# A change to a kernel

A Trainium2 kernel in Tile. Each change is traced through the code before it is run; then its result is given, and at the end why.

## The inputs

From the reference program:

~~~python
D_MODEL = 1024
BATCH = 1
SEQ = 512
DEPTH = 1
CHUNK = 64
EPS = 1e-6
D_A = D_MODEL
CONV_A = 3
D_B = D_MODEL
LRU_HEADS = 16
LRU_BW = D_B // LRU_HEADS
CONV_B = 4
LRU_C = 8.0
D_C = D_MODEL
RWKV_HEAD = 64
RWKV_HEADS = D_C // RWKV_HEAD
R_W = 64
R_A = 64
R_V = 32
R_G = 128
LNX_EPS = RWKV_HEAD * 1e-5
D_FF = 4 * D_MODEL
N_BRANCH = 3
COLS_A = 3 * D_A
COLS_B = 2 * D_B
COLS_GATE = N_BRANCH * D_MODEL
COLS_C = 3 * D_C + R_W + R_A + R_G
N_IN = COLS_A + COLS_B + COLS_GATE + COLS_C
kernel_name = "hybrid_conv_rglru_rwkv7_block"
_drawn_inputs = setup_inputs
def setup_inputs(seed: int = 0) -> dict:
    key = jax.random.key(seed)
    ks = iter(jax.random.split(key, 48))
    L = DEPTH
    def nrm(shape, scale):
        return jax.random.normal(next(ks), shape, jnp.float32) * scale
    def uni(shape, lo, hi):
        return jax.random.uniform(next(ks), shape, jnp.float32, lo, hi)
    rad = uni((L, D_B), 0.9, 0.999)
    lru_a_param = jnp.log(jnp.expm1(-jnp.log(rad)))
    LV = max(L - 1, 0)
    return {
        "x": nrm((BATCH, SEQ, D_MODEL), 1.0),
        "norm1_g": 1.0 + nrm((L, D_MODEL), 0.05),
        "w_in": nrm((L, D_MODEL, N_IN), D_MODEL ** -0.5),
        "merge_b": nrm((L, COLS_GATE), 0.01),
        "conv_a_w": nrm((L, CONV_A, D_A), CONV_A ** -0.5),
        "lru_conv_w": nrm((L, CONV_B, D_B), CONV_B ** -0.5),
        "lru_conv_b": nrm((L, D_B), 0.01),
        "lru_wa": nrm((L, LRU_HEADS, LRU_BW, LRU_BW), LRU_BW ** -0.5),
        "lru_ba": nrm((L, D_B), 0.01),
        "lru_wi": nrm((L, LRU_HEADS, LRU_BW, LRU_BW), LRU_BW ** -0.5),
        "lru_bi": nrm((L, D_B), 0.01),
        "lru_a_param": lru_a_param,
        "rwkv_mu": uni((L, COLS_C), 0.0, 1.0),
        "rwkv_w0": uni((L, D_C), -6.0, 1.0),
        "rwkv_w2": nrm((L, R_W, D_C), 0.1 * R_W ** -0.5),
        "rwkv_a0": nrm((L, D_C), 0.1),
        "rwkv_a2": nrm((L, R_A, D_C), 0.1 * R_A ** -0.5),
        "rwkv_g2": nrm((L, R_G, D_C), R_G ** -0.5),
        "rwkv_kk": 0.85 + nrm((L, D_C), 0.05),
        "rwkv_ka": 1.0 + nrm((L, D_C), 0.05),
        "rwkv_rk": nrm((L, RWKV_HEADS, RWKV_HEAD), 0.1),
        "rwkv_lnx_g": 1.0 + nrm((L, D_C), 0.05),
        "rwkv_lnx_b": nrm((L, D_C), 0.01),
        "rwkv_v0": 1.0 + nrm((LV, D_C), 0.1),
        "rwkv_v1": nrm((LV, D_MODEL, R_V), D_MODEL ** -0.5),
        "rwkv_v2": nrm((LV, R_V, D_C), 0.1 * R_V ** -0.5),
        "w_out": nrm((L, D_MODEL, D_MODEL), D_MODEL ** -0.5),
        "norm2_g": 1.0 + nrm((L, D_MODEL), 0.05),
        "mlp_w1": nrm((L, D_MODEL, D_FF), D_MODEL ** -0.5),
        "mlp_w2": nrm((L, D_FF, D_MODEL), D_FF ** -0.5),
        "final_g": 1.0 + nrm((D_MODEL,), 0.05),
    }
def setup_inputs(seed=0):
    import zlib
    import numpy as np
    out = dict(_drawn_inputs(seed))
    spreads = {}
    factors = {'merge_b': 8.0,
     'lru_conv_b': 8.0,
     'lru_ba': 173.692,
     'lru_bi': 64.0,
     'rwkv_w2': 8.0,
     'rwkv_a0': 5.036,
     'rwkv_a2': 5.255,
     'rwkv_kk': 4.772,
     'rwkv_ka': 4.207,
     'rwkv_lnx_g': 4.028,
     'rwkv_lnx_b': 29.548}
    for name, (base, spread) in spreads.items():
        noise = np.random.default_rng([zlib.crc32(name.encode()), seed]).standard_normal(out[name].shape)
        drawn = base * np.exp(spread * noise) if base else spread * noise
        out[name] = __import__('jax').numpy.asarray(drawn.astype(out[name].dtype))
    for name, factor in factors.items():
        out[name] = (out[name] * factor).astype(out[name].dtype)
    return out
~~~

## The kernel

This version passes the check below. Parts that the changes do not touch are left out, as marked.

~~~python
from contextlib import ExitStack
import numpy as np
import concourse.bass as bass
import concourse.tile as tile
from concourse import mybir
from concourse._compat import with_exitstack
F32 = mybir.dt.float32
F32R = mybir.dt.float32r
I32 = mybir.dt.int32
AF = mybir.ActivationFunctionType
ALU = mybir.AluOpType
AX = mybir.AxisListType.X
PSUM = bass.MemoryType.PSUM
DRAM = bass.MemoryType.DRAM
P = 128
OFF, OFFS, OFFP = 160, 20, 30
CP, CPV, CPI, CPC, CPN = 150, 20, 0, 20, 5
HOT = 6000
N_LA, N_TT, NINV, NG_T, N_LOAD = 8, 1, 24, 4, 6
N_KRV = 22
FILL = {1: (4, 13, 5), 2: (36, 13, 5), 3: (4, 13, 5)}
R0, R1, R2, R3 = 0.85, 0.8, 0.85, 1.6
NWARM = 2
NL, AHEAD = 3, 4
NPAIR, NPS = 16, 8
S = 512
AL, ALM = 256, 2048
D = 1024
KT = 8
NG = 4
NC = 8
L = 64
FF = 4096
NF = FF // P
EPS = 1e-6
LNX_EPS = 64e-5
CW = 0.6065306597126334
GELU_C = 1.5957691216057308
RSQ = 1597463007.0
PAR_N = ["mu_k", "mu_r", "kk", "ka", "rk", "w0", "a0"]
PAR_Q = ["ba", "bi", "mga", "mgb", "mgc", "mu_v", "ca0", "ca1", "ca2", "lc0", "lc1", "lc2", "lc3",
         "lcb", "ap", "lg", "lb"]
PAR = PAR_N + PAR_Q + ["n1", "n2"]
PI = {n: i for i, n in enumerate(PAR)}
HEADS = tuple((x, h) for x in range(8) for h in (1, 0))
def perm_q(q):
    g, h = q // 2, q % 2
    return np.concatenate([np.arange(64) + 64 * (4 * g + 2 * jj + h) for jj in range(2)])
PERM = np.concatenate([perm_q(q) for q in range(8)])
C_B, C_C, C_X, C_XB, C_GB, C_GA = 0, 1024, 2048, 3072, 4096, 5120
C_R, C_K, C_V, C_LR = 8192, 9216, 10240, 11264
def chunk_plan():
    cols, names = [], {}
    def add(name, c):
        names[name] = len(cols)
        cols.append(c)
    nat = lambda base, j: base + np.arange(128) + 128 * j
    per = lambda base, q: base + perm_q(q)
    add(("lr", 0), C_LR + np.arange(128))
    add(("lr", 1), C_LR + 128 + np.arange(128))
    for g in range(NG):
        for jj in range(2):
            add(("k", 2 * g + jj), nat(C_K, 2 * g + jj))
            add(("r", 2 * g + jj), nat(C_R, 2 * g + jj))
        for h in range(2):
            add(("v", 2 * g + h), per(C_V, 2 * g + h))
    for q in range(8):
        for nm, base in (("c", C_C), ("x", C_X), ("b", C_B), ("ga", C_GA), ("xb", C_XB),
                         ("gb", C_GB), ("gatb", C_GA + 1024), ("gc", C_GA + 2048)):
            add((nm, q), per(base, q))
    return cols, names
COLS, CN = chunk_plan()
@with_exitstack
def block_kernel(ctx, tc, xt, win, par, mulr, sw, wout, w1, w2, fg, cst, eyes, out):
    nc = tc.nc
    v, ac, gp, pe, sy = nc.vector, nc.scalar, nc.gpsimd, nc.tensor, nc.sync
    def tt(o, a, b, op):
        return v.tensor_tensor(out=o, in0=a, in1=b, op=op)
    def stt(o, a, s, b, op0, op1):
        return v.scalar_tensor_tensor(out=o, in0=a, scalar=s, in1=b, op0=op0, op1=op1)
    def ts2(o, a, s1, s2, op0, op1):
        return v.tensor_scalar(out=o, in0=a, scalar1=s1, scalar2=s2, op0=op0, op1=op1)
    MUL, ADD, SUB, MAX = ALU.mult, ALU.add, ALU.subtract, ALU.max
    def f(t):
        return t.bitcast(F32)
    cp = ctx.enter_context(tc.tile_pool(name="cp", bufs=1))
    wp = ctx.enter_context(tc.tile_pool(name="wp", bufs=2))
    dp = ctx.enter_context(tc.tile_pool(name="dp", bufs=1, space=DRAM))
    ident = cp.tile([P, P], F32, name="ident")
    bd = cp.tile([P, P], F32R, name="bd")
    mask = cp.tile([P, P], F32, name="mask")
    part = cp.tile([P, len(PAR), KT], F32, name="part")
    mul = cp.tile([P, 2], F32, name="mul")
    epst = cp.tile([P, 1], F32, name="epst")
    x2d = dp.tile([4, P, D], F32, name="x2d")
    pv = lambda n, j: part[:, PI[n], j:j + 1]
    def load_w(src):
        with tc.high_priority(offset=OFF):
            w = new_w()
            sy.dma_start(w[0], src)
            split_w(w, slice(0, D))
            return w
    def new_w():
        return (wp.tile([P, D], F32, tag="raw", name="raw", bufs=2),
                wp.tile([P, D], F32R, tag="whi", name="whi", bufs=3, align_bytes=AL),
                wp.tile([P, D], F32R, tag="wlo", name="wlo", bufs=3, align_bytes=AL))
    def split_w(w, sl):
        raw, hi, lo = w
        ac.copy(hi[:, sl], raw[:, sl])
        tt(lo[:, sl], raw[:, sl], f(hi[:, sl]), SUB)
    def load_half(w, src, i):
        sl = slice(i * S, (i + 1) * S)
        sy.dma_start(w[0][:, sl], src[:, sl])
        split_w(w, sl)
    def wslice(w, kt):
        sl = slice(kt * P, (kt + 1) * P)
        return w[1][:, sl], w[2][:, sl]
    def split(pool, src, tag, rows=slice(0, P), bufs=None):
        th, tl = tag if type(tag) is tuple else (tag + "h", tag + "l")
        hi = pool.tile([P, S], F32R, tag=th, name=th, bufs=bufs)
        lo = pool.tile([P, S], F32R, tag=tl, name=tl, bufs=bufs)
        ac.copy(hi[rows], src)
        tt(lo[rows], src, f(hi[rows]), SUB)
        return hi, lo
    def mm3(ps, wh, wl, xh, xl, start=True, stop=True):
        pe.matmul(ps, wh, xh, start=start, stop=False)
        pe.matmul(ps, wh, xl, start=False, stop=False)
        pe.matmul(ps, wl, xh, start=False, stop=stop)
    def pin(n, mm):
        if not n:
            mm()
            return
        with tc.high_priority(offset=HOT):
            m = mm()
        if m is not None:
            tc.keep_in_program_order(m)
    def rsqrt(x, y, t):
        ts2(y.bitcast(I32), x.bitcast(I32), -0.5, RSQ, MUL, ADD)
        for _ in range(3):
            tt(t, x, y, MUL)
            stt(t, t, -0.5, y, MUL, MUL)
            stt(y, t, 1.5, y, ADD, MUL)
    def rsqrt_rows(pool, o, ps, low, scale=1.0):
        w = pool.tile([P, S], F32, tag="rqw", name="rqw")
        q = pool.tile([P, 3, 16], F32, tag="rqq", name="rqq")
        v.transpose(w, ps)
        wv = w.rearrange("p (b j) -> p b j", j=32)[:, :, 0]
        if scale == 1.0:
            v.tensor_scalar(out=q[:, 0], in0=wv, scalar1=low, scalar2=None, op0=MAX)
        else:
            ts2(q[:, 0], wv, scale, low, MUL, ADD)
        rsqrt(q[:, 0], q[:, 1], q[:, 2])
        v.transpose(o, q[:, 1].unsqueeze(2).to_broadcast([P, 16, 32]))
    ht_ctx = ExitStack()
    htp = ht_ctx.enter_context(tc.tile_pool(name="htp", bufs=1, side="right"))
    hh = htp.tile([P, KT, S], F32R, name="hh", align_bytes=AL)
    hl = htp.tile([P, KT, S], F32R, name="hl", align_bytes=AL)
    ps = ExitStack()
    pp = ps.enter_context(tc.tile_pool(name="pp", bufs=3, space=PSUM))
    pm = ps.enter_context(tc.tile_pool(name="pm", bufs=2, space=PSUM))
    pc = ps.enter_context(tc.tile_pool(name="pc", bufs=1, space=PSUM))
    pro_ctx = ExitStack()
    pro = pro_ctx.enter_context(tc.tile_pool(name="pro", bufs=1, side="right"))
    gr_ctx = ExitStack()
    sp = gr_ctx.enter_context(tc.tile_pool(name="sp", bufs=1))
    HT = S // 2
    def bv_tile(q, dt=F32):
        return sp.tile([P, S], dt, tag=f"bv{q}", name="bv" if dt == F32 else "ml", align_bytes=AL)
    BV = [None] * KT
    lgh, lgl = (sp.tile([P, S], F32R, name=n) for n in ("lgh", "lgl"))
    dv = sp.tile([P, 7, KT], F32, name="dv")
    PL = sp.tile([P, NG, 2, NC], F32, name="PL")
    p1_ctx = ExitStack()
    p1 = p1_ctx.enter_context(tc.tile_pool(name="p1", bufs=1))
    xT = p1.tile([P, KT, S], F32, tag="AXt", name="xT")
    xgh_ = [p1.tile([P, 4, S], F32R, tag=t, name="xgh") for t in ("BKT", "Z")]
    xgh = lambda kt: xgh_[kt // 4][:, kt % 4]
    xgl = pro.tile([P, KT, S], F32R, name="xgl", align_bytes=AL)
    rsb = pro.tile([P, S], F32, name="rsb")
    ones = pro.tile([P, P], F32, name="ones")
    zer = p1.tile([P, S], F32, tag="dg", name="zer")
    gp.memset(zer, 0.0)
    gp.memset(ones, 1.0)
    n1t = pro.tile([P, KT], F32, name="n1t")
# ... lines 185 to 196 left out
    one = cp.tile([P, 1], F32, name="one")
    gp.memset(one, 1.0)
    wu = pc.tile([P, S], F32, tag="pu", name="wu")
    for i in range(NWARM):
        pe.matmul(wu, ones, zer, start=True, stop=True)
    pst = pm.tile([P, S], F32, tag="pm", name="pst")
    warm = pro.tile([P, 1], F32, name="warm")
    ac.activation(warm, epst[:, 0:1], AF.Tanh)
    t_lr0 = pp.tile([P, S], F32, tag="pp", name="pp")
    sqp_ctx = ExitStack()
    sqp = sqp_ctx.enter_context(tc.tile_pool(name="sqp", bufs=1))
    for kt in range(KT):
        sq = (p1 if kt % 2 else sqp).tile([P, S], F32, tag=f"v{kt // 2 % 2}" if kt % 2 else f"sq{kt // 2}", name="sq")
        ac.activation(xgh(kt), xT[:, kt], AF.Copy, scale=n1t[:, kt:kt + 1])
        stt(xgl[:, kt], xT[:, kt], n1t[:, kt:kt + 1], f(xgh(kt)), MUL, SUB)
        with tc.high_priority(offset=OFFP):
            ac.activation(sq, xT[:, kt], AF.Square)
# ... lines 214 to 218 left out
    with tc.high_priority(offset=OFFP):
        rsqrt_rows(pro, rsb, pst, EPS, 1.0 / D)
    c0 = pro.tile([P, P], F32, name="c0")
# ... lines 222 to 226 left out
    def pro_scale():
        for kt in range(KT):
            tt(xT[:, kt], xT[:, kt], rsb, MUL)
            ac.activation(hh[:, kt], xT[:, kt], AF.Copy, scale=n1t[:, kt:kt + 1])
            stt(hl[:, kt], xT[:, kt], n1t[:, kt:kt + 1], f(hh[:, kt]), MUL, SUB)
        ac.copy(bd, c0)
    def proj_raw(w, t):
        for kt in range(KT):
            mm3(t, *wslice(w, kt), xgh(kt), xgl[:, kt], start=kt == 0, stop=kt == KT - 1)
    mpd = dp.tile([KT, P, S], F32, name="mpd")
    axd = dp.tile([NC, P, NG, 2, 4, L], F32, name="axd")
    bkd = dp.tile([NC, P, NG, 2, P], F32, name="bkd")
    rtd = dp.tile([NC, P, NG, 2, L], F32, name="rtd")
    ttd = dp.tile([L, NG, NC * 4, L], F32, name="ttd")
    vtd = dp.tile([NC, L, NG, 4, L], F32, name="vtd")
    lad = [dp.tile([P, 32, 32], F32, name=f"lad{p_}") for p_ in range(2)]
    odd = [dp.tile([L, 32, 32], F32, name=f"odd{p_}") for p_ in range(2)]
    smk = p1.tile([P, S], F32, name="smk")
    gp.memset(smk, 1.0)
    gp.memset(smk.rearrange("p (c t) -> p c t", c=NC)[:, :, 0:1], 0.0)
    def proj(name):
        w = load_w(win[CN[name]])
        t = pp.tile([P, S], F32, tag="pp", name="pp")
        for kt in range(KT):
            wh, wl = wslice(w, kt)
            mm3(t, wh, wl, hh[:, kt], hl[:, kt], start=kt == 0, stop=kt == KT - 1)
            if kt % 2 == 1 and kt < KT - 1:
                yield
        return t
    def drain(gen):
        for _ in gen:
            pass
    def shift(pt, mu, omu, o):
        ac.activation(o, pt, AF.Copy, scale=omu)
        stt(o[:, 1:], pt[:, 0:S - 1], mu, o[:, 1:], MUL, ADD)
    sqp_ctx.close()
    pk_ctx = ExitStack()
    pk = pk_ctx.enter_context(tc.tile_pool(name="pk", bufs=1))
    def W(tag, bufs=1):
        return wk.tile([P, S], F32, tag=tag, name=tag, bufs=bufs)
    def WP(tag, bufs=1):
        return pk.tile([P, S], F32, tag=tag, name=tag, bufs=bufs)
    def unscaled(t, tag):
        o = pro.tile([P, S], F32, tag=tag, name=tag)
        tt(o, t, rsb, MUL)
        return o
    t_lr1 = pp.tile([P, S], F32, tag="pp", name="pp")
    proj_raw(wlr[1], t_lr1)
    omul = p1.tile([P, 2], F32, name="omul")
    for i, (n, c) in enumerate((("mu_k", -1.0), ("mu_r", -1.0), ("ka", -0.5), ("mu_v", -1.0))):
        ts2(dv[:, i], part[:, PI[n]], c, 1.0, MUL, ADD)
    half = part[:, PI["w0"]:PI["mgc"] + 1]
    v.tensor_scalar(out=half, in0=half, scalar1=0.5, scalar2=None, op0=MUL)
    v.tensor_scalar(out=part[:, PI["ka"]], in0=part[:, PI["ka"]], scalar1=0.5, scalar2=None, op0=MUL)
# ... lines 281 to 286 left out
    t_k0 = pp.tile([P, S], F32, tag="pp", name="pp")
    proj_raw(load_w(win[CN[("k", 0)]]), t_k0)
    t_r0 = pc.tile([P, S], F32, tag="pS", name="r0")
    proj_raw(load_w(win[CN[("r", 0)]]), t_r0)
    ac.activation(lr[0:64], lr[0:64], AF.Tanh)
    lws = p1.tile([P, S], F32R, name="lws")
    las = p1.tile([P, S], F32R, name="las")
    ac.copy(lws[0:64], lr[0:64])
    tt(lws[64:128], lr[0:64], f(lws[0:64]), SUB)
    ac.copy(las[64:128], lr[64:128])
    tt(las[0:64], lr[64:128], f(las[64:128]), SUB)
    with tc.high_priority(offset=OFFS):
        pro_scale()
    lg = WP("rs")
    shift(unscaled(t_lr1, "us1"), mul[:, 1:2], omul[:, 1:2], lg)
    ac.activation(lg, lg, AF.Tanh, scale=0.5)
    ts2(lg, lg, 0.5, 0.5, MUL, ADD)
    ac.copy(lgh, lg)
    tt(lgl, lg, f(lgh), SUB)
    k0 = WP("ks")
    shift(unscaled(t_k0, "us0"), pv("mu_k", 0), dvp(OMK, 0), k0)
# ... lines 308 to 311 left out
    t0, t1, t2 = (p1.tile([P, KT], F32, name=f"spt{i}") for i in range(3))
# ... lines 313 to 327 left out
    def load_sw(pool, tag, j, a, n):
        raw = wp.tile([P, 2, P], F32, tag="swr", name="swr", bufs=2)
        sy.dma_start(raw[:, 0:n], sw[j, :, a:a + n])
        hi = pool.tile([P, n, P], F32R, tag=tag + "h", name=tag + "h", bufs=1)
        lo = pool.tile([P, n, P], F32R, tag=tag + "l", name=tag + "l", bufs=1)
        ac.copy(hi, raw[:, 0:n])
        m = tt(lo, raw[:, 0:n], f(hi), SUB)
        if tag == "swc":
            tc.keep_in_program_order(m)
        return hi, lo
    def c3(t):
        return t.rearrange("p (c t) -> p c t", c=NC)
    class G:
        pass
    def krv(g, G_):
        G_.AR = pk.tile([P, 2, NC, 2, L], F32, tag="AR", name="AR")
        G_.BK = pk.tile([P, 2, NC, 2, L], F32, tag="BK", name="BK")
        vs = [p1.tile([P, S], F32, tag=f"v{h}", name=f"v{h}") for h in range(2)]
        for jj in range(2):
# ... lines 347 to 361 left out
            pw = pm.tile([P, S], F32, tag="pm", name="pw")
            pe.matmul(pw, swh[:, 0], lws, start=True, stop=False)
            pe.matmul(pw, swl[:, 0], lws, start=False, stop=True)
            sig = WP("a1")
            ac.activation(sig, pw, AF.Tanh, bias=pv("w0", j), scale=0.5)
            ac.activation(sig, sig, AF.Identity, bias=one[:, 0:1])
            pa = pm.tile([P, S], F32, tag="pm", name="pa")
# ... lines 369 to 373 left out
            pn = pm.tile([P, S], F32, tag="pm", name="pn")
# ... lines 375 to 378 left out
            stt(kk, ks, pv("kk", j), kk, MUL, MUL)
            cum = WP("a2")
            v.tensor_tensor_scan(out=cum, data0=smk, data1=sig, initial=0.0, op0=MUL, op1=ADD)
            PP = pk.tile([P, NC, L + 1], F32, tag="PPt", name="PPt")
# ... lines 383 to 385 left out
            v.tensor_copy(PL[:, g, jj], PP[:, :, L])
            pinv = WP("a3")
            ac.activation(pinv, cum, AF.Exp, scale=0.5 * CW)
            stt(G_.AR[:, jj, :, 0], c3(kk), -1.0, PP[:, :, 0:L], MUL, MUL)
# ... lines 390 to 392 left out
            stt(G_.BK[:, jj, :, 0], c3(t_), 0.5, c3(pinv), MUL, MUL)
            kp = WP("a2")
            ac.activation(kp, av, AF.Identity, scale=pv("ka", j), bias=dvp(OKA, j))
            tt(kp, kp, ks, MUL)
# ... lines 397 to 399 left out
            for h in range(2):
                r = slice(64 * h, 64 * h + 64)
                stt(rk[h][64 * jj:64 * jj + 64], rs[r], part[r, PI["rk"], j:j + 1], kp[r], MUL, MUL)
        for jj in range(2):
# ... lines 404 to 406 left out
            gp.dma_start(rtd[:, :, g, jj].rearrange("c p t -> p c t"), G_.AR[:, jj, :, 1])
        rk = [split(pk, rk[h], ("a1", "a3") if h else "b") for h in range(2)]
        for h in range(2):
            q = 2 * g + h
# ... lines 411 to 413 left out
        for h in range(2):
            pb = pm.tile([P, S], F32, tag="pm", name="pb")
# ... lines 416 to 420 left out
        for b in range(2):
            pt = pm.tile([P, 2, 2, P], F32, tag="pm", name="pV")
# ... lines 423 to 425 left out
            vt = p1.tile([P, 2, 2, P], F32, tag="vt", name="vt", bufs=2)
            ac.copy(vt, pt)
            for i in range(2):
                c = 2 * (2 * b + i)
# ... lines 430 to 432 left out
    def four_banks(name):
        return [pc.tile([P, 4, P], F32, tag=t, name=name) for t in ("pu", "pS", "py")] + \
            [pm.tile([P, 4, P], F32, tag="pm", name=name)]
    def amat(g, G_):
        G_.AX = p1.tile([P, 2, NC, 4, L], F32, tag="AXt", name="AXt")
        for c4 in range(2):
            pts = four_banks("pA")
            for i in range(16):
                ci, jj, h = i // 4, 1 - i // 2 % 2, i % 2
                c = 4 * c4 + ci
                rows = slice(64 * h, 64 * h + 64)
                pin(True, lambda: pe.matmul(pts[2 * h + jj][:, ci], G_.BK[rows, jj, c], G_.AR[rows, jj, c],
                                 start=True, stop=True))
# ... lines 446 to 461 left out
        BKT = p1.tile([P, NC, 2, P], F32, tag="BKT", name="BKT")
        for c2, pt in enumerate(four_banks("pB")):
            for i in range(4):
                c, jj = 2 * c2 + i // 2, i % 2
                pin(c2 + i, lambda: pe.transpose(pt[:, i], G_.BK[:, jj, c].rearrange("p a t -> p (a t)"), ident))
            ac.copy(BKT[:, 2 * c2:2 * c2 + 2].rearrange("p c j t -> p (c j) t"), pt)
        gp.dma_start(bkd[:, :, g].rearrange("c p j x -> p c (j x)"), BKT.rearrange("p c j x -> p c (j x)"))
        yield
    def inverse(pr):
        Z = p1.tile([P, 2, 32, 32], F32, tag="Z", name="Z")
        la, xt = Z[:, 0], Z[:, 1]
        dg = p1.tile([P, 32, 32], F32, tag="dg", name="dg")
# ... lines 474 to 476 left out
        for _ in range(N_LA):
# ... lines 478 to 487 left out
        for _ in range(N_TT):
# ... lines 489 to 492 left out
        for _ in range(N_TT):
# ... lines 494 to 496 left out
        for gi in range(2):
            for b in range(2):
                r, t = 64 * b + 32 * gi, slice(32 * b, 32 * b + 32)
                gp.dma_start(ttd[t, 2 * pr + gi, :, t], TT[r:r + 32])
        for _ in range(NINV):
            yield CPI
        for half in range(2):
            pg = pm.tile([P, 16, 32], F32, tag="pm", name="pG")
            for n in range(32):
                i, gi = n // 2, n % 2
                l, r, o = 16 * half + i, slice(32 * gi, 32 * gi + 32), slice(64 + 32 * gi, 96 + 32 * gi)
                pin(n, lambda: pe.matmul(pg[o, i], od[r, l], d1[r, l], start=True, stop=True))
            ac.copy(gs[64:128, 16 * half:16 * half + 16], pg[64:128])
            yield
        for _ in range(NG_T):
            yield 0
        for half in range(2):
            pg = pm.tile([P, 16, 32], F32, tag="pm", name="pT")
            for n in range(32):
                i, gi = n // 2, n % 2
                l, r, o = 16 * half + i, slice(32 * gi, 32 * gi + 32), slice(64 + 32 * gi, 96 + 32 * gi)
                pin(n + half, lambda: pe.matmul(pg[r, i], gs[o, l], TT[o, l], start=True, stop=True))
            ac.copy(od[:, 16 * half:16 * half + 16], pg[0:64])
            yield
        for gi in range(2):
            gp.dma_start(ttd[0:32, 2 * pr + gi, :, 32:64], od[32 * gi:32 * gi + 32])
    C = {"St": None, "c": 0}
    def load_chunk(c):
        ax = C["ph2"].tile([P, NG, 2, 4, L], F32, tag="ax", name="ax", bufs=2)
        sv = C["ph2"].tile([P, NG, 4, L], F32, tag="sv", name="sv", bufs=2)
        tc_ = C["ph2"].tile([L, NG, 4, L], F32, tag="tc", name="tc", bufs=2)
        rt = C["ph2"].tile([P, 8, L], F32, tag="rt", name="rt", bufs=2)
        bk = C["ph2"].tile([P, 8, P], F32, tag="bk", name="bk", bufs=2)
# ... lines 530 to 540 left out
    def by_tile(t):
        return t.rearrange("p (g j) v -> p g j v", j=2)
    def chain():
        nxt = load_chunk(0)
        for _ in range(N_LOAD):
            yield CPC
        for c in range(NC):
# ... lines 548 to 551 left out
            pu = pc.tile([P, 8, L], F32, tag="pu", name="pu")
            rows = slice(64, 128) if St is None else slice(0, 128)
            if St is not None:
                v.tensor_copy(sv[0:64, :, 0:2], by_tile(St[0:64]))
                ac.copy(sv[0:64, :, 2:4], by_tile(St[64:128]))
            for n, (x, h) in enumerate(HEADS):
                g, e = x // 2, 2 * h + x % 2
                pin(n, lambda: pe.matmul(pu[64 * h:64 * h + 64, x], ax[rows, g, 0, e], sv[rows, g, e],
                                 start=True, stop=True))
            u0 = C["ph2"].tile([L, NG, 4, L], F32, tag="u0", name="u0")
            v.tensor_copy(u0[:, :, 0:2], by_tile(pu[0:64]))
            ac.copy(u0[:, :, 2:4], by_tile(pu[64:128]))
            py = pc.tile([P, 8, L], F32, tag="py", name="py")
            def out_mm(x, h, w, y, first, last, behind):
                pin(behind, lambda: pe.matmul(py[64 * h:64 * h + 64, x], w, y, start=first and x == 0, stop=last,
                                              skip_group_check=True))
            if St is not None:
                for x, h in HEADS:
                    r = slice(64 * h, 64 * h + 64)
                    out_mm(x, h, rt[r, x], St[r, x], True, False, True)
            yield CPC
# ... lines 573 to 575 left out
            v.tensor_copy(sv[0:64, :, 0:2], by_tile(pu[0:64]))
            ac.copy(sv[0:64, :, 2:4], by_tile(pu[64:128]))
            yield CPC
            Sn = None
            if c < NC - 1:
                pS = pc.tile([P, 8, L], F32, tag="pS", name="pS")
# ... lines 582 to 585 left out
                Sn = C["ph2"].tile([P, 8, L], F32, tag="St", name="St", bufs=2)
# ... lines 587 to 589 left out
                else:
                    tm = C["ph2"].tile([P, 8, L], F32, tag="Stm", name="Stm")
                    tt(tm, pS, St, ADD)
                    tt(Sn, tm, pl, MUL)
            for n, (x, h) in enumerate(HEADS):
                g, e = x // 2, 2 * h + x % 2
                out_mm(x, h, ax[:, g, 1, e], sv[:, g, e], St is None, True, n or c < NC - 1)
            ac.copy(C["Y"][:, c], py)
            C["St"] = Sn
            if c % 2 == 1:
# ... lines 600 to 603 left out
    def norm(c_lo, c_hi):
        n = 8 * (c_hi - c_lo)
        Y = C["Y"][:, c_lo:c_hi].rearrange("p c x v -> p (c x) v")
        st = C["ph2"].tile([P, 3, 16], F32, tag="gst", name="gst")
# ... lines 608 to 610 left out
        sq = C["ph2"].tile([P, 16, L], F32, tag="ysq", name="ysq")[:, 0:n]
# ... lines 612 to 616 left out
    def fin_m(g):
        ys = [C["ph2"].tile([P, S], F32, tag="ym", name="ym", bufs=2) for _ in range(2)]
        for th in range(2):
            pt = pm.tile([P, 4, P], F32, tag="pm", name="pYt")
            for i in range(4):
                pe.transpose(pt[:, i], C["Y"][:, 4 * th + i, 2 * g:2 * g + 2].rearrange("p j v -> p (j v)"), ident)
            for h in range(2):
                tl = slice(HT * th, HT * th + HT)
                tt(ys[h][:, tl].rearrange("p (c t) -> p c t", t=L), pt[:, :, 64 * h:64 * h + 64],
                   GQ[2 * g + h][:, tl].rearrange("p (c t) -> p c t", t=L), MUL)
        for h in range(2):
            q, y = 2 * g + h, ys[h]
            tt(y, y, BV[q], ADD)
            GQ[q], BV[q] = gq_tile(q, F32R), bv_tile(q, F32R)
            ac.copy(GQ[q], y)
            tt(BV[q], y, f(GQ[q]), SUB)
        yield
    def gate(q):
        yc = wk.tile([P, S], F32, tag="g3", name="yc")
        gp.dma_start(yc, mpd[q])
        gt = wk.tile([P, S], F32, tag="gc", name="gc")
        t = yield from proj(("gc", q))
        ac.activation(gt, t, AF.Tanh, bias=pv("mgc", q), scale=0.5)
        swh, swl = load_sw(wk, "swc", q, 4, 1)
        pg = pm.tile([P, S], F32, tag="pm", name="pg2")
# ... lines 642 to 644 left out
        ac.activation(GQ[q], gt, AF.Copy, scale=dvp(HLG, q))
# ... lines 646 to 648 left out
    def ab(q):
        px = W("u2")
        t = yield from proj(("xb", q))
        ac.copy(px, t)
        u = W("u1")
        ac.activation(u, px, AF.Identity, scale=pv("lc3", q), bias=pv("lcb", q))
# ... lines 655 to 659 left out
        t = yield from proj(("gb", q))
        ac.copy(gb, t)
        yield
        gt = W("u5")
        t = yield from proj(("gatb", q))
        ac.activation(gt, t, AF.Tanh, bias=pv("mgb", q), scale=0.5)
# ... lines 666 to 668 left out
        t = yield from proj(("c", q))
        ac.copy(cs, t)
        yield
        swh, swl = load_sw(wk, "swb", q, 2, 2)
        pga = pm.tile([P, S], F32, tag="pm", name="pga")
        mm3(pga, swh[:, 0], swl[:, 0], uh, ul)
        ga = W("u2")
        ac.activation(ga, pga, AF.Tanh, bias=pv("ba", q), scale=0.5)
        pgi = pm.tile([P, S], F32, tag="pm", name="pgi")
        mm3(pgi, swh[:, 1], swl[:, 1], uh, ul)
        gi = W("u3")
        ac.activation(gi, pgi, AF.Tanh, bias=pv("bi", q), scale=0.5)
        stt(u, gi, 1.0, u, ADD, MUL)
        a = W("u4")
        ac.activation(a, ga, AF.Exp, scale=dvp(N4, q), bias=dvp(N4, q))
        ac.activation(ga, ga, AF.Tanh, scale=dvp(P4, q), bias=dvp(P4, q))
        g2 = W("u3")
        ac.activation(g2, gb, AF.Square)
        ac.activation(g2, g2, AF.Copy, scale=0.044715, bias=1.0)
        tt(g2, g2, gb, MUL)
        ac.activation(g2, g2, AF.Tanh, scale=0.5 * GELU_C)
        stt(gb, g2, 1.0, gt, ADD, MUL)
        a2 = W("u5")
        ac.activation(a2, a, AF.Square)
        stt(ga, a2, 1.0, ga, ADD, MUL)
        ac.activation(ga, ga, AF.Sqrt)
        v.memset(ga[:, 0:1], 1.0)
# ... lines 696 to 701 left out
        t = yield from proj(("x", q))
        ac.copy(xs, t)
        tt(cs, xs, cs, MUL)
        y = W("g3")
        ac.activation(y, cs, AF.Copy, scale=pv("ca2", q))
# ... lines 707 to 710 left out
        t = yield from proj(("b", q))
        ac.copy(bs, t)
        tt(y, bs, y, MUL)
        yield
        gt = W("g1")
        t = yield from proj(("ga", q))
        ac.activation(gt, t, AF.Tanh, bias=pv("mga", q), scale=0.5)
# ... lines 718 to 721 left out
    def chainit(*gens):
        for x_ in gens:
            yield from x_
    def weave(crit, fill, r, base=CP):
        acc, cp = 0.0, base
        while True:
            with tc.high_priority(offset=cp):
                c = next(crit, weave)
            if c is weave:
                break
            cp = base if c is None else c
            acc += r
            while acc >= 1.0:
                acc -= 1.0
                next(fill, None)
    M = {}
    wk_ctx = ExitStack()
    wk = wk_ctx.enter_context(tc.tile_pool(name="wk", bufs=1, side="right"))
    GS = [G() for _ in range(NG)]
# ... lines 741 to 743 left out
        for _ in range(lead):
# ... lines 745 to 747 left out
        for _ in krv(g, GS[g]):
# ... lines 749 to 754 left out
        for _ in range(gap):
# ... lines 756 to 771 left out
    C["ph2"] = ph2_ctx.enter_context(tc.tile_pool(name="ph2", bufs=1))
    GQ = [None] * KT
    def gq_tile(q, dt=F32):
        return C["ph2"].tile([P, S], dt, tag=f"gq{q}", name="gq" if dt == F32 else "mh", align_bytes=AL)
    C["Y"] = C["ph2"].tile([P, NC, 8, L], F32, name="Y")
    ss2 = cp.tile([P, 2, 4], F32, name="ss2")
    h2_ctx, xr_ctx = ExitStack(), ExitStack()
    def fill_chain():
# ... lines 780 to 788 left out
        h2p = h2_ctx.enter_context(tc.tile_pool(name="h2p", bufs=1, side="right"))
        M["h2h"] = h2p.tile([P, KT, S], F32R, name="h2h", align_bytes=ALM)
        M["h2l"] = h2p.tile([P, KT, S], F32R, name="h2l", align_bytes=ALM)
        xrp = xr_ctx.enter_context(tc.tile_pool(name="xrp", bufs=1, side="right"))
        M["xrp"] = xrp
        x2T = M["x2T"] = xrp.tile([P, KT, S], F32, name="x2T")
# ... lines 795 to 802 left out
    def w_out_end(mo, acc):
        x2 = M["x2T"][:, mo]
        tt(x2, acc, x2, ADD)
        hi = M["h2h"][:, mo]
        ac.activation(hi, x2, AF.Copy, scale=pv("n2", mo))
        stt(M["h2l"][:, mo], x2, pv("n2", mo), f(hi), MUL, SUB)
    def w_out():
        for mo in range(KT):
            w = load_w(wout[mo])
            acc = pp.tile([P, S], F32, tag="pp", name="acc")
            for q in range(KT):
                mm3(acc, *wslice(w, q), GQ[q], BV[q], start=q == 0, stop=q == KT - 1)
            w_out_end(mo, acc)
    def to_tokens(th):
        for i in (2 * th, 2 * th + 1):
            for half in range(2):
                tp = pm.tile([P, S], F32, tag="pm", name="tp")
# ... lines 820 to 822 left out
                st = M["xrp"].tile([P, S], F32, tag="st", name="st", bufs=2)
                v.tensor_copy(st, tp)
                gp.dma_start(x2d[i, :, half * S:(half + 1) * S], st)
                sj = M["xrp"].tile([P, S], F32, tag="sj", name="sj")
                ac.activation(sj, tp, AF.Square, accum_out=ss2[:, half, i:i + 1])
                yield
    def token_roots(o):
        q = cp.tile([P, 3, 4], F32, name="rsq")
# ... lines 831 to 833 left out
        ones_r = cp.tile([P, P], F32R, name="ones_r")
        ac.copy(ones_r, one.to_broadcast([P, P]))
        dg = M["xrp"].tile([P, 4, P], F32, tag="sj", name="dgr")
        tt(dg, ident.unsqueeze(1).to_broadcast([P, 4, P]), q[:, 1].unsqueeze(2).to_broadcast([P, 4, P]), MUL)
        hi, lo = (M["xrp"].tile([P, S], F32R, tag="st", name=n, bufs=2) for n in ("dgh", "dgl"))
        dg = dg.rearrange("p i t -> p (i t)")
        ac.copy(hi, dg)
        tt(lo, dg, f(hi), SUB)
        for _ in range(5):
            yield
        pr = pm.tile([P, S], F32, tag="pm", name="rt")
        pe.matmul(pr, ones_r, hi, start=True, stop=False)
        pe.matmul(pr, ones_r, lo, start=False, stop=True)
        ac.copy(o, pr)
    fc = fill_chain()
    weave(chain(), fc, R3)
# ... lines 850 to 854 left out
    NP_ = NPAIR
    HS = S // 2
    with tc.tile_pool(name="mw", bufs=2) as mw, \
            tc.tile_pool(name="apool", bufs=1) as apool, \
            ExitStack() as apool2:
        def half_tiles(p):
            one_ = [apool.tile([P, 2, HS], F32R if p < NPS else F32, tag="ATh", name="ATh", bufs=NP_ + 1,
                               align_bytes=AL)]
            if p < NPS:
                one_.append(apool.tile([P, 2, HS], F32R, tag="ATl", name="ATl", bufs=NPS, align_bytes=AL))
            two_ = ap2.tile([P, 3, HS], F32, name=f"at2_{p}")
            three_ = ap2.tile([P, 2, HS], F32, name=f"at3_{p}")
            return one_, two_, three_
        def mlp1(t, w, beside=None, keep=False):
            for kt in range(KT):
                wh, wl = wslice(w, kt)
                mm3(t, wh, wl, h2h[:, kt], h2l[:, kt], start=kt == 0, stop=kt == KT - 1)
                if beside and (kt) % 2 == 1:
                    next(beside, None)
            if beside and not keep:
                drain(beside)
        AT, ONE = [None] * NP_, [None] * NP_
        rsb = mw.tile([P, S], F32, tag="rsb", name="rsb2", bufs=1)
        def relu2_row(fi, t):
            r = mw.tile([P, S], F32, tag="r", name="r")
            stt(r, t, 0.0, rsb, MAX, MUL)
            p, odd_ = fi // 2, fi % 2
            if not odd_:
                AT[p] = half_tiles(p)
            t1_, t2_, t3_ = AT[p]
            a12, s2, a22, s3, s4 = t2_[:, 0], t2_[:, 1], t2_[:, 2], t3_[:, 0], t3_[:, 1]
            rv = (r[:, 0:HS], r[:, HS:S])
            if not odd_:
                ONE[p] = mw.tile([P, 2, HS], F32, tag="one", name="one", bufs=1) if p < NPS else t1_[0]
                ac.activation(ONE[p][:, 0], rv[0], AF.Square)
                ac.activation(s3, rv[1], AF.Square)
            else:
                rr = r.rearrange("p (h t) -> p h t", h=2)
                ac.activation(t2_[:, 0:3:2], rr, AF.Square)
                a11, s1 = ONE[p][:, 0], ONE[p][:, 1]
                tt(s1, s3, a22, SUB)
                tt(s2, s1, a11, SUB)
                tt(s4, a12, s2, ADD)
                tt(s3, a11, s3, SUB)
                if p < NPS:
                    ac.copy(t1_[0], ONE[p])
                    tt(t1_[1], ONE[p], f(t1_[0]), SUB)
        wait_ = []
        for fi in range(NF):
            t = pc.tile([P, S], F32, tag=("pu", "pS", "py")[fi], name="p1") if fi < 3 else \
                pp.tile([P, S], F32, tag="pp", name="p1")
            w = load_w(w1[fi])
            if fi == 2:
                roots = token_roots(rsb)
            mlp1(t, w, to_tokens(fi) if fi < 2 else roots if fi < 4 else None, fi == 2)
            if fi == 3:
                xr_ctx.close()
                ap2 = apool2.enter_context(tc.tile_pool(name="ap2", bufs=1))
            wait_.append((fi, t))
            if fi >= 3:
                for x_ in wait_:
                    relu2_row(*x_)
                wait_.clear()
        ac.activation(epst, epst, AF.Sqrt)
        gp.memset(epst, EPS)
        h2_ctx.close()
        with tc.tile_pool(name="fin", bufs=1, side="right") as fin:
            xr = fin.tile([P, 4, D], F32, name="xr2")
            bank = lambda pool, tag: pool.tile([P, S], F32, tag=tag, name="acc")
            BX = [bank(pp, "pp"), bank(pp, "pp")]
            BZ = [bank(pp, "pp"), bank(pm, "pm")]
            BY = [bank(pm, "pm"), bank(pc, "pu")]
            BW = [bank(pc, "pS"), bank(pc, "py")]
            begun = set()
            H0, H1 = slice(0, S), slice(S, D)
            def prod(b, xs, ws, last=False, tiles=(0, 1)):
                xh, xl = xs
                wh, wl = ws
                for i in tiles:
                    ms = slice(i * P, (i + 1) * P)
                    for n, (x_, w_) in enumerate(((xh, wh), (xl, wh), (xh, wl))):
                        pe.matmul(b[i], x_[:, ms], w_, start=id(b[i]) not in begun, stop=last and n == 2,
                                  skip_group_check=True)
                        begun.add(id(b[i]))
            def fold(b, i, tok, hs):
                if b is BX and hs is H1:
                    tt(xr[:, tok, hs], xr[:, tok, hs], b[i], SUB)
                else:
                    tt(xr[:, tok, hs], b[i], xr[:, tok, hs], ADD)
            def spare(shape, name, dt=F32R):
                return apool.tile(shape, dt, tag="ATl", name=name, bufs=NPS, align_bytes=AL)
            def parts(raw, tag, n):
                hi, lo = (spare([P, n, HS], tag + t) if n == 2 else
                          fin.tile([P, n, HS], F32R, tag=tag + t, name=tag + t, bufs=2, align_bytes=AL)
                          for t in "hl")
                ac.copy(hi, raw)
                tt(lo, raw, f(hi), SUB)
                return [(hi[:, k], lo[:, k]) for k in range(n)]
            def two(w):
                return (w[1][:, H0], w[2][:, H0]), (w[1][:, H1], w[2][:, H1])
            nraw = [0]
            def new_w2():
                nraw[0] += 1
                raw = fin.tile([P, D], F32, tag="raw", name="raw") if nraw[0] % 3 == 0 else \
                    wp.tile([P, D], F32, tag="raw", name="raw", bufs=2)
                return (raw,) + tuple(wp.tile([P, D], F32R, tag=t, name=t, bufs=3, align_bytes=AL)
                                      for t in ("whi", "wlo"))
            TT_ = [None] * NP_
            ev = lambda p: 2 * p
            od_ = lambda p: 2 * p + 1
            def prep1(p):
                with tc.high_priority(offset=OFF):
                    w = new_w2()
                    sy.dma_start(w[0], w2[ev(p)])
                    TT_[p] = mw.tile([P, S], F32, tag="r", name="T") if p < 2 else \
                        mw.tile([P, S], F32, tag="one", name="T", bufs=1) if p == 2 else \
                        apool.tile([P, S], F32, tag="ATh", name="T", bufs=NP_ + 1, align_bytes=AL)
                    tt(TT_[p], w[0][:, H1], w[0][:, H0], ADD)
                    ac.copy(w[1][:, H0], w[0][:, H0])
                    tt(w[2][:, H0], w[0][:, H0], f(w[1][:, H0]), SUB)
                    ac.copy(w[1][:, H1], TT_[p])
                    tt(w[2][:, H1], TT_[p], f(w[1][:, H1]), SUB)
                    if p >= NPS:
                        return w, parts(AT[p][0][0], "a2", 2)
                    h_, l_ = AT[p][0]
                    return w, [(h_[:, k], l_[:, k]) for k in range(2)]
            def prep2(p):
                with tc.high_priority(offset=OFF):
                    w = new_w2()
                    sy.dma_start(w[0][:, H0], w2[od_(p)][:, H0])
                    T = TT_[p]
                    tt(w[0][:, H1], w[0][:, H0], T, ADD)
                    split_w(w, slice(0, D))
                    th, tl = spare([P, S], "th"), spare([P, S], "tl")
                    ac.copy(th, T)
                    tt(tl, T, f(th), SUB)
                    return w, (th, tl), parts(AT[p][1], "a3", 3)
            def prep3(p):
                with tc.high_priority(offset=OFF):
                    w = new_w2()
                    sy.dma_start(w[0][:, H0], w2[od_(p)][:, H1])
                    sy.dma_start(w[0][:, H1], w2[ev(p)][:, H1])
                    tt(w[0][:, H1], w[0][:, H0], w[0][:, H1], ADD)
                    split_w(w, slice(0, D))
                    return w, parts(AT[p][2], "a2", 2)
            def sum2(p, after):
                if p < NP_:
                    x_ = f(after[:, 0:1])
                    m = gp.tensor_tensor(out=fin.tile([P, 1], F32, tag="gate", name="gate", bufs=2), in0=x_, in1=x_,
                                         op=MUL)
                    tc.keep_in_program_order(m)
                    m = gp.dma_start(TT_[p], w2[od_(p)][:, H1], accum_op=ADD)
                    tc.keep_in_program_order(m)
            sums = fin.tile([P, 4, 2], F32, name="fss")
            x0f = [None] * 4
            def first(i, o):
                x0f[i] = o
                junk = mw.tile([P, S], F32, tag="one", name="fj", bufs=1)
                ac.activation(junk, xr[:, i, H0], AF.Square, accum_out=sums[:, i, 0:1])
                gp.tensor_tensor(out=o, in0=xr[:, i, H0], in1=fgt[0], op=MUL)
            def second(i, b):
                ss, x1, o = sums[:, i], xr[:, i, H1], x0f[i]
                sd = fin.tile([P, 2], F32, tag="fsd", name="fsd", bufs=2)
                if b is not None:
                    tt(x1, b, x1, ADD)
                junk = mw.tile([P, S], F32, tag="one", name="fj", bufs=1)
                ac.activation(junk, x1, AF.Square, accum_out=ss[:, 1:2])
                tt(sd[:, 0:1], ss[:, 0:1], ss[:, 1:2], ADD)
                ac.activation(sd[:, 1:2], sd[:, 0:1], AF.Sqrt, bias=epst[:, 0:1], scale=1.0 / D)
                v.reciprocal(sd[:, 0:1], sd[:, 1:2])
                stt(x1, x1, sd[:, 0:1], fgt[1], MUL, MUL)
                sy.dma_start(out[i, :, S:D], x1)
                ac.activation(o, o, AF.Copy, scale=sd[:, 0:1])
                (ac if i == 1 else sy).dma_start(out[i, :, 0:S], o)
            for p in range(NP_):
                w, a_ = prep1(p)
                w0, w1_ = two(w)
                if p % 2 == 0 and p // 2 < 4:
                    sy.dma_start(xr[:, p // 2], x2d[p // 2])
                prod(BX, a_[0], w0, p == NP_ - 1)
                prod(BZ, a_[1], w1_, p == NP_ - 1)
                if p >= NP_ - AHEAD:
                    sum2(p - NP_ + AHEAD, w[1])
            with tc.high_priority(offset=OFF):
                for i in range(2):
                    fold(BX, i, i, H0)
                    fold(BZ, i, 2 + i, H1)
            for p in range(NP_):
                w, t_, a_ = prep2(p)
                sum2(p + AHEAD, w[1])
                w0, w1_ = two(w)
                prod(BY, a_[0], w0, p == NP_ - 1)
                prod(BW, a_[2], w1_, p == NP_ - 1)
                prod(BX, a_[1], t_, p == NP_ - 1)
            with tc.high_priority(offset=OFF):
                for i in range(2):
                    fold(BX, i, i, H1)
                    fold(BY, i, i, H0)
                    fold(BW, i, 2 + i, H0)
            fgt = [fin.tile([P, S], F32, tag="a3h", name="fgt", bufs=2, align_bytes=AL) for _ in range(2)]
            late = []
            for p in range(NP_):
                if p == NP_ // 2:
                    for t, hs in zip(fgt, (H0, H1)):
                        sy.dma_start(t, fg[:, hs].to_broadcast([P, S]))
                if p == NP_ // 2 + 2:
                    for i in range(2):
                        first(i, mw.tile([P, S], F32, tag="r", name="x0f"))
                    ac.activation(fin.tile([P, 1], F32, name="rt0"), sums[:, 1, 0:1], AF.Sqrt)
                w, a_ = prep3(p)
                w0, w1_ = two(w)
                if p < NP_ - NL:
                    prod(BZ, a_[1], w0)
                else:
                    late.append((a_[1], w0))
                prod(BX, a_[0], w1_, p == NP_ - 1)
            with tc.high_priority(offset=OFF):
                for i in range(2):
                    for hs in (H0, H1):
                        fold(BX, i, 2 + i, hs)
            for i in range(2):
                first(2 + i, spare([P, S], "x0f", F32))
            for i in range(2):
                second(2 + i, None)
            for i in range(2):
                for n, (xs, ws) in enumerate(late):
                    prod(BZ, xs, ws, n == NL - 1, (i,))
                with tc.high_priority(offset=OFF):
                    second(i, BZ[i])
        ps.close()
def pack(inp):
    g = {k: np.ascontiguousarray(np.asarray(a)) for k, a in inp.items()}
    z = {}
    z["xt"] = g["x"].reshape(S, D).T.reshape(KT, P, S)
    win = g["w_in"][0]
    cols = np.concatenate(COLS)
    z["win"] = win[:, cols].reshape(KT, P, len(COLS), P).transpose(2, 1, 0, 3).reshape(len(COLS), P, 1024)
    nat = lambda a: a.reshape(KT, P).T
    per = lambda a: a[PERM].reshape(KT, P).T
    mu = g["rwkv_mu"][0]
    vecs = {"mu_k": mu[1024:2048], "mu_r": mu[0:1024], "kk": g["rwkv_kk"][0], "ka": g["rwkv_ka"][0],
            "w0": g["rwkv_w0"][0], "a0": g["rwkv_a0"][0], "rk": g["rwkv_rk"][0].reshape(-1),
            "mu_v": mu[2048:3072], "ap": g["lru_a_param"][0], "lcb": g["lru_conv_b"][0],
            "ba": g["lru_ba"][0], "bi": g["lru_bi"][0], "lg": g["rwkv_lnx_g"][0],
            "lb": g["rwkv_lnx_b"][0], "mga": g["merge_b"][0][0:1024],
            "mgb": g["merge_b"][0][1024:2048], "mgc": g["merge_b"][0][2048:3072],
            "n1": g["norm1_g"][0], "n2": g["norm2_g"][0]}
    for i in range(3):
        vecs[f"ca{i}"] = g["conv_a_w"][0, i]
    for i in range(4):
        vecs[f"lc{i}"] = g["lru_conv_w"][0, i]
    z["par"] = np.stack([(per if n in PAR_Q else nat)(vecs[n]) for n in PAR], axis=1)
    z["mulr"] = mu[3072:3328].reshape(2, P).T
    sw = np.zeros((8, P, 5, P), np.float32)
    g2 = g["rwkv_g2"][0][:, PERM]
    for j in range(8):
        js = slice(j * P, (j + 1) * P)
        sw[j, 0:64, 0] = g["rwkv_w2"][0][:, js]
        sw[j, 64:128, 0] = g["rwkv_w2"][0][:, js]
# ... lines 1114 to 1116 left out
        for jj in range(2):
            hd = PERM[j * P + 64 * jj] // 64
            r = slice(64 * jj, 64 * jj + 64)
            sw[j, r, 2, r] = g["lru_wa"][0, hd]
            sw[j, r, 3, r] = g["lru_wi"][0, hd]
# ... lines 1122 to 1133 left out
    z["eyes"] = np.tile(np.eye(32, dtype=np.float32).reshape(1, 1024), (P, 1))
    return {k: np.ascontiguousarray(a, dtype=a.dtype) for k, a in z.items()}
_NAMES = ["xt", "win", "par", "mulr", "sw", "wout", "w1", "w2", "fg", "cst", "eyes"]
def kernel(**inputs):
# ... lines 1138 to 1142 left out
    for n in _NAMES:
        a = z[n]
        arrays[f"in_{n}"] = a
        args.append(nc.dram_tensor(f"in_{n}", a.shape, mybir.dt.from_np(a.dtype), kind="ExternalInput").ap())
    o = nc.dram_tensor("out_0", (4, P, D), F32, kind="ExternalOutput").ap()
# ... lines 1148 to 1152 left out
~~~

## The check

Each version is built for the chip and then run in the instruction-level simulator with its race detector on. The run must end, and the outputs must be finite and agree with the reference within bounds. A version can fail by a data race, a semaphore race, a deadlock, NaN or inf, wrong values, a read of memory that it has not written, or a refusal by the build. The simulator fills memory that was never written with NaN and refuses most reads of bytes that still belong to an earlier tile. Tile gives a tile its slot at its first write; tiles of one tag take their slots in the order in which the code first writes them, while other ready work may be reordered; a deadlock over slots is found when the kernel is built. The race detector takes semaphore waits and drains, with what follows from them, as order. Queue order serves between TensorE's matmuls and transposes, except in the row-tile case below; on another engine it does not order a compute instruction's write after an earlier compute instruction's read, whatever the distance. It also counts as data races, when nothing orders them, two engines on one PSUM bank and 32-partition quadrant, reads included; two matmuls from different row tiles of one tiling mode into one bank and quadrant; and two Pool instructions in which different Q7 cores both read or both write the same 16 partitions, the cores being counted from each operand's start partition. A wait on an engine's compute instruction covers its earlier compute instructions. Most reads of SBUF or PSUM bytes last written under another tensor's name are refused, padding included.

## Change 1, to the kernel above

~~~diff
--- before.py
+++ after.py
@@ -21,7 +21,7 @@
 FILL = {1: (4, 13, 5), 2: (36, 13, 5), 3: (4, 13, 5)}
 R0, R1, R2, R3 = 0.85, 0.8, 0.85, 1.6
 NWARM = 2
-NL, AHEAD = 3, 4
+NL, AHEAD = 4, 4
 NPAIR, NPS = 16, 8
 S = 512
 AL, ALM = 256, 2048
@@ -995,8 +995,18 @@
                     sy.dma_start(w[0][:, H0], w2[od_(p)][:, H1])
                     sy.dma_start(w[0][:, H1], w2[ev(p)][:, H1])
                     tt(w[0][:, H1], w[0][:, H0], w[0][:, H1], ADD)
-                    split_w(w, slice(0, D))
-                    return w, parts(AT[p][2], "a2", 2)
+                    if p < NP_ - NL:
+                        split_w(w, slice(0, D))
+                        return two(w), parts(AT[p][2], "a2", 2)
+                    bh, bl, sh, sl = (apool.tile([P, S], F32R, tag="ATh", name="late", bufs=NP_ + 1, align_bytes=AL)
+                                      for _ in range(4))
+                    ac.copy(bh, w[0][:, H0])
+                    tt(bl, w[0][:, H0], f(bh), SUB)
+                    split_w(w, H1)
+                    s34 = AT[p][2].rearrange("p k t -> p (k t)")
+                    ac.copy(sh, s34)
+                    tt(sl, s34, f(sh), SUB)
+                    return ((bh, bl), two(w)[1]), [(sh[:, hf], sl[:, hf]) for hf in (slice(0, HS), slice(HS, S))]
             def sum2(p, after):
                 if p < NP_:
                     x_ = f(after[:, 0:1])
@@ -1061,8 +1071,7 @@
                     for i in range(2):
                         first(i, mw.tile([P, S], F32, tag="r", name="x0f"))
                     ac.activation(fin.tile([P, 1], F32, name="rt0"), sums[:, 1, 0:1], AF.Sqrt)
-                w, a_ = prep3(p)
-                w0, w1_ = two(w)
+                (w0, w1_), a_ = prep3(p)
                 if p < NP_ - NL:
                     prod(BZ, a_[1], w0)
                 else:
~~~

### Trace

1. The diff, hunk by hunk.
 - Constants: `NL` goes from 3 to 4, so the deferred set becomes p = 12..15.
 - `prep3`: for p < 12 it returns `two(w)` and the old `parts(...)`. For p ≥ 12 it writes four [128, 512] F32R tiles of tag "ATh" in `apool` (`bh, bl, sh, sl`), splits only the H1 half of `w`, and takes the activations from `AT[p][2]` through a flattened view.
 - Third product loop: unpacks `(w0, w1_), a_ = prep3(p)`. The tags touched are ATh (17 slots), whi/wlo (3 each) and ATl (8). The PSUM banks touched are those of BZ and BX.

2. Shapes and indices of the returned values. Early trip p = 0: `two(w)` gives `((w[1][:, H0], w[2][:, H0]), (w[1][:, H1], w[2][:, H1]))`, which unpacks to `w0` and `w1_` as before. `two` is defined before `prep3`, and the loop does not use `w` afterwards; `sum2(.., w[1])` appears only in loops one and two. Last early trip p = 11: same path, with `prod(BZ, a_[1], w0)` issued at once because 11 < 12. Trip p = 12: the return is `((bh, bl), two(w)[1])` and a list of two pairs. `a_[0]` is `sh[:, 0:256], sl[:, 0:256]` and `a_[1]` is columns 256:512.

3. Does the flattened view keep the k index? `three_` is [P, 2, HS], `rearrange("p k t -> p (k t)")` puts k outermost, so columns 0:256 are k = 0 and 256:512 are k = 1. `parts` gave `hi[:, 0]` and `hi[:, 1]`, the same data. In `prod`, `ms` is 0:128 or 128:256, inside 256 columns, and `w_` is 512 wide, which fills one bank of 512 fp32. `bh` as a whole tile is 512 wide, equal to `w[1][:, H0]` with `H0 = slice(0, S)`. Values match.

4. Who writes the new operands before they are read? `w[0][:, H0]` comes from the first DMA, H1 from the second DMA and the in-place sum. `ac.copy(bh, w[0][:, H0])` and `tt(bl, w[0][:, H0], f(bh), SUB)` reproduce what `split_w` did for H0. `split_w(w, H1)` writes `w[1][:, H1]` and `w[2][:, H1]`. The question is whether the unwritten H0 halves of `w[1]`, `w[2]` are read for p ≥ 12. `two(w)[1]` takes only the H1 pair, and building the H0 views in `two` reads no memory. `sh` and `sl` come from `AT[p][2]`, written by `relu2_row` as `s3` and `s4`: `s3` is `t3_[:, 0]` and `s4` is `t3_[:, 1]`, both halves. No unwritten byte is read.

5. Legality. `ac.copy` and `tt` read and write SBUF only, all from partition 0, so the two SBUF inputs of each `tt` start in one quadrant. That closes the Vector hang the Trainium skill gives on its Vector engine page. The matmul operands are F32R tiles produced as F32R, like those from `split_w` and `parts`, with the same `align_bytes=AL`. No new instruction runs on Pool.

6. ATh slots, counted. Tiles first written: `half_tiles(p)` for p = 0..15 gives 16. `prep1` for p = 3..15 gives 13 `T` tiles (p = 0, 1 use "r", p = 2 uses "one"). Then 4 × 4 = 16 late tiles. Slots: `NP_ + 1` = 17. The late tiles stay live until the final products, since `late` holds `bh, bl` and `a_[1]`. Sixteen live tiles fit 17 slots provided all 29 older tiles can be released first, which needs checking.

7. Release of the older 29. `AT[p][0]` for p < 8 is read by `prod` in the first loop; for p ≥ 8 by `parts(AT[p][0][0], ...)` in `prep1`. `TT_[p]` is last read in `prep2(p)` by `tt(w[0][:, H1], ...)`, `ac.copy(th, T)` and `tt(tl, T, ...)`. The accumulating DMA of `sum2` into `TT_[p]` is issued for p = 0..15 at latest in trip 11 of the second loop (`p + AHEAD` = 15), before `prep2(15)` reads it. None of these accesses waits on the third loop. At p = 12 at most 13 `T` tiles could linger, and they drain by second-loop work alone. For p = 15 the sixteenth late tile takes one of the last two free slots. Sixteen late tiles fit in 17 slots once the older ones are released, so no late tile waits on another. No cycle.

8. Could high priority (OFF = 160) start a late tile ahead of a `T`? Tiles of one tag are first written in code order, and every `T` is written in loop one, so no late tile overtakes one. Among the four late tiles of one trip the order is `bh, bl, sh, sl`, and each `tt` needs only the `ac.copy` before it. Closed.

9. Other tags. whi/wlo: formerly three late weights filled all three slots after the last trip; now `w` of p ≥ 12 is needed only for `w1_`, read by `prod(BX, a_[0], w1_, ...)` in the same trip, so the slots turn over. ATl: the late `parts` formerly held six of eight slots, with the two `x0f` tiles taking the remainder; now the late entries hold none, and the `x0f` tiles wait only on p = 11 or earlier products, which are not deferred. Raw slots: the H0 reads by `bh` and `bl` replace those by `split_w`; the release comes no later than the trip's own copies.

10. Slot reuse as a race. `sl` and `bl` are Vector writes over slots Vector, Scalar and the accumulating DMA used. Off TensorE, queue order would not suffice for a write after a read on one engine. But the release of a tile depends on all its accessors, and Tile emits the waits from it; the late tile's first write waits on that release. The Scalar and Vector accesses to the late tiles themselves are tracked as read-after-write, and the PE's reads likewise. The change adds no manual edge or critical section.

11. BZ accumulation. BZ was begun in loop one, so `start` is False everywhere after; the fold into `xr[:, 2 + i, H1]` reads it before the third-loop products by code order on the same tile. Third loop: trips 0..11 add, then four late entries add, with `n == NL - 1` = 3 stopping on the fourth. Each of the 16 trips contributes once per i, so nothing is lost or doubled. By the Trainium skill's PSUM page a matmul without the first flag adds where the written bit is set; BZ has its bits set by loop one and keeps them, since no other group starts in those banks. `second(i, BZ[i])` still follows its own `prod`.

12. Space. ATh stays at 17 slots of 2 KiB: [P, 512] of 4 bytes equals [P, 2, 256] of 4 bytes. No new tag or pool is added, and `apool` is still open. No growth.

13. Weighing. The omitted lines do not touch these tiles. The riskiest new access is the sixteenth ATh tile held to the end beside the old `T` tiles; 16 of 17 slots with every `T` read in `prep2` closes it. The halves of `w[1]` left unwritten are closed by `two(w)[1]`. Forecast: the run ends with values equal to the previous ones apart from summation order, and the check passes.

Verdict before the run: it passes the check (chance of passing: 92 in 100).

### Result

The version passed the check.

## Why change 1 passed

A near version deadlocked:

~~~text
DeadlockException: Deadlock detected!
Tile s3h_9245 (needed by I-9247, InstTensorCopy from kernel.py::1008) is waiting for a slot of tag 'a3h' of pool 'fin' (bufs=2); all of that tag's slots are held by fgt_8927, fgt_8928.
Tile whi_9308 (needed by I-9321, InstTensorCopy from kernel.py::109) is waiting for a slot of tag 'whi' (without tag= or offset=, a tile's tag is its name) of pool 'wp' (bufs=3); all of that tag's slots are held by whi_9230, whi_9256, whi_9282.
If the tiles on a line above must be live at the same time, raise bufs= for their tag or give some of them another tag.
  line 1158, in kernel: with tile.TileContext(nc) as tc:
~~~

From that version to this one:

~~~diff
--- before.py
+++ after.py
@@ -927,5 +927,5 @@
             BW = [bank(pc, "pS"), bank(pc, "py")]
             begun = set()
-            H0, H1, H2 = slice(0, S), slice(S, D), slice(0, HS)
+            H0, H1 = slice(0, S), slice(S, D)
             def prod(b, xs, ws, last=False, tiles=(0, 1)):
                 xh, xl = xs
@@ -999,14 +999,13 @@
                         split_w(w, slice(0, D))
                         return two(w), parts(AT[p][2], "a2", 2)
-                    held = [apool.tile([P, S], F32R, tag="ATh", name="late", bufs=NP_ + 1, align_bytes=AL)
-                            for _ in range(4)]
-                    for raw, h_, l_ in ((w[0][:, H0], held[0], held[1]), (AT[p][2][:, 1], held[2][:, H2], held[3][:, H2])):
-                        ac.copy(h_, raw)
-                        tt(l_, raw, f(h_), SUB)
+                    bh, bl, sh, sl = (apool.tile([P, S], F32R, tag="ATh", name="late", bufs=NP_ + 1, align_bytes=AL)
+                                      for _ in range(4))
+                    ac.copy(bh, w[0][:, H0])
+                    tt(bl, w[0][:, H0], f(bh), SUB)
                     split_w(w, H1)
-                    hs = [fin.tile([P, HS], F32R, tag="a3" + t, name="s3" + t, bufs=2, align_bytes=AL) for t in "hl"]
-                    ac.copy(hs[0], AT[p][2][:, 0])
-                    tt(hs[1], AT[p][2][:, 0], f(hs[0]), SUB)
-                    return ((held[0], held[1]), two(w)[1]), [hs, (held[2][:, H2], held[3][:, H2])]
+                    s34 = AT[p][2].rearrange("p k t -> p (k t)")
+                    ac.copy(sh, s34)
+                    tt(sl, s34, f(sh), SUB)
+                    return ((bh, bl), two(w)[1]), [(sh[:, hf], sl[:, hf]) for hf in (slice(0, HS), slice(HS, S))]
             def sum2(p, after):
                 if p < NP_:
~~~

The likeliest break is where the activation halves of the four late trips live. `fgt` takes both slots of tag `a3h` in `fin` (`bufs=2`) at its first writes, the `sy.dma_start(t, fg[:, hs].to_broadcast([P, S]))` of trip 8 of the third loop, before the late trips 12 to 15. It keeps them until `first` has read `fgt[0]` and `second` has read `fgt[1]`, after that loop.

The near version put half 0 of `AT[p][2]` in `hs`, tag `"a3" + t`. The message names this: `s3h_9245` waits for an `a3h` slot held by `fgt_8927` and `fgt_8928`. That copy feeds `prod(BX, a_[0], ...)`, BX feeds the folds, and the folds feed `first(2 + i, ...)` and `second`, which alone release `fgt`. This closes the cycle. The `whi_9308` line is likely a consequence: the blocked products keep three weight tiles live.

Here `ac.copy(sh, s34)` and `tt(sl, s34, f(sh), SUB)` put both halves in `ATh`. Four trips hold 4 × 4 = 16 of its `NP_ + 1` = 17 slots, and the 13 `T` tiles in that tag are last read in `prep2`, which does not wait on the third loop. Only the H1 halves of `whi` and `wlo` serve these trips, and `prod(BX, ...)` reads them in the same trip. The deciding rule, that a tile waits for a slot until the holder's last accesses, is shown by the message.

The trace in hindsight. The forecast was right. Steps 6 and 7 decided it: 16 + 13 = 29 earlier `ATh` tiles, 16 late ones in 17 slots, and the last `sum2` issued in trip 11 of the second loop, all of which recount correctly. Step 9 correctly frees `whi`, `wlo` and `ATl`. The trace never mentioned that `fgt` occupies `a3h`, though this version allocates nothing further from that tag. Step 13's "The omitted lines do not touch these tiles" rests on lines not printed. The pass settles the doubt over `ATh` slots and over the unwritten H0 halves in the simulator; behaviour on a chip is not run.

To carry over. When operands are held to the end of a loop, list every tile already living in the chosen tag, including ones such as `fgt` that borrow it for a later phase, and check that their last accesses do not depend on the new tile.
